# A change to a kernel

A Trainium2 kernel in raw Bass for eight cores. Each change is traced through the code before it is run; then its result is given, and at the end why.

## The inputs

From the reference program:

~~~python
D_MODEL = 1024
BATCH = 4
SEQ = 4096
DEPTH = 1
N_META = 16
CONV_WIDTH = D_MODEL
CONV_KERNEL = 31
POOL_WIDTH = D_MODEL
POOL_WINDOWS = (2, 4, 8, 16)
N_POOL_GROUPS = len(POOL_WINDOWS)
POOL_GROUP_DIM = POOL_WIDTH // N_POOL_GROUPS
N_BRANCHES = 2
D_FF = int(math.ceil(8 * D_MODEL / 3 / 256) * 256)
D_IN = 2 * CONV_WIDTH + POOL_WIDTH + N_BRANCHES * D_MODEL
RMS_EPS = 1e-6
LN_EPS = 1e-5
kernel_name = "hybrid_conv_pool_gated_encoder_block"
def setup_inputs(seed: int = 0) -> dict:
    key = jax.random.key(seed)
    ks = jax.random.split(key, 24)
    f32 = jnp.float32
    L, D = DEPTH, D_MODEL
    def nrm(k, shape, fan_in):
        return jax.random.normal(k, shape, f32) * (fan_in ** -0.5)
    def gain(k, shape):
        return 1.0 + 0.05 * jax.random.normal(k, shape, f32)
    return {
        "x": jax.random.normal(ks[0], (BATCH, SEQ, D), f32),
        "meta_tokens": jax.random.normal(ks[1], (N_META, D), f32),
        "g_mix": gain(ks[2], (L, D)),
        "w_in": nrm(ks[3], (L, D, D_IN), D),
        "b_gate": 0.02 * jax.random.normal(ks[4], (L, N_BRANCHES * D), f32),
        "w_dw": nrm(ks[5], (L, CONV_KERNEL, CONV_WIDTH), CONV_KERNEL),
        "b_dw": 0.02 * jax.random.normal(ks[6], (L, CONV_WIDTH), f32),
        "ln_g": gain(ks[7], (L, CONV_WIDTH)),
        "ln_b": 0.02 * jax.random.normal(ks[8], (L, CONV_WIDTH), f32),
        "w_conv_out": nrm(ks[9], (L, CONV_WIDTH, D), CONV_WIDTH),
        "w_pool": nrm(ks[10], (L, N_POOL_GROUPS, POOL_GROUP_DIM, POOL_GROUP_DIM), POOL_GROUP_DIM),
        "pool_scale": gain(ks[11], (L, POOL_WIDTH)),
        "w_pool_out": nrm(ks[12], (L, POOL_WIDTH, D), POOL_WIDTH),
        "w_o": nrm(ks[13], (L, D, D), D),
        "g_ffn": gain(ks[14], (L, D)),
        "w_ffn_gate": nrm(ks[15], (L, D, D_FF), D),
        "w_ffn_up": nrm(ks[16], (L, D, D_FF), D),
        "w_ffn_down": nrm(ks[17], (L, D_FF, D), D_FF),
        "g_final": gain(ks[18], (D,)),
    }
~~~

## The kernel

This version passes the check below.

~~~python
import numpy as np
import ml_dtypes
import concourse.bass as bass
import concourse.mybir as mybir
from concourse.bass_utils import run_bass_kernel_spmd
F32 = mybir.dt.float32
BF16 = mybir.dt.bfloat16
ALU = mybir.AluOpType
AF = mybir.ActivationFunctionType
D = 1024
KC = 8
SEQ = 4096
BATCH = 4
NMETA = 16
DFF = 2816
NFC = DFF // 128
NCORES = 8
TOK = 2048
TT = 1024
NT = TOK // TT
NB = TT // 512
HALO = 15
EXT = TT + 2 * HALO + 1
REPW = EXT - 3
EXTP = 1056
XROWS = TOK + 2 * HALO + 1
WINS = (2, 4, 8, 16)
RMS_EPS = 1e-6
LN_EPS = 1e-5
GRAN = 64
PSUM_G0 = 10_000_000
RING = 26
UNIT = 1024
PC_BGA, PC_BGB, PC_BDW, PC_LNG, PC_LNB, PC_PSC = 0, 8, 16, 24, 32, 40
PC_COLS = 48
P1_STEPS = ["v0", "v1", "p6", "v2", "c0", "p7", "v3", "c1", "w3", "p4", "v4", "c2", "p5", "v5", "c3", "w2",
            "p2", "v6", "c4", "p3", "v7", "c5", "w1", "p0", "c6", "p1", "c7", "w0"]
P2_STEPS = ["G0", "G1", "P0", "P1", "G2", "P2", "Y0.0", "Y1.0", "Y2.0", "Y0.1", "Y1.1", "Y2.1"]
for _c in range(3, KC):
    P2_STEPS += [f"G{_c}", f"P{_c}", f"Y{_c}.0", f"Y{_c}.1"]
def unit_order():
    names = []
    for st in P1_STEPS:
        c = st[1:]
        if st[0] == "v":
            names += [f"val{c}", f"gate{c}"]
        elif st[0] == "p":
            names.append(f"pool{c}")
        elif st[0] == "c":
            names.append(f"cl{c}")
        elif st[0] == "w":
            names.append(f"wp{c}")
    for st in P2_STEPS:
        c = st[1:].split(".")[0]
        if st[0] == "G":
            names += [f"gA{c}", f"gB{c}"]
        elif st[0] == "P":
            names.append(f"po{c}")
        elif st[0] == "Y" and f"co{c}" not in names:
            names.append(f"co{c}")
    names += [f"wo{k}" for k in range(KC)]
    for f in range(NFC):
        names += [f"fg{f}", f"fu{f}"]
    names += [f"fd{h}_{t}" for h in range(2) for t in range(NFC // 2)]
    return names
UNITS = unit_order()
NU = len(UNITS)
class Prod:
    def __init__(self, sem, inc):
        self.sem = sem
        self.inc = inc
        self.count = 0
class Rec(Prod):
    def __init__(self, name, sem, is_pe=False):
        super().__init__(sem, 1)
        self.name = name
        self.is_pe = is_pe
        self.ops = []
        self.waited = {}
class Sched:
    def __init__(self, nc):
        self.nc = nc
        self.bases = {}
        self.lw = {}
        self.rd = {}
        self.gcache = {}
    def gran(self, ap):
        name = ap.tensor.name
        if name not in self.bases:
            return ()
        key = (name, ap.offset, tuple(ap.ap), str(ap.dtype))
        g = self.gcache.get(key)
        if g is not None:
            return g
        base = self.bases[name]
        esz = mybir.dt.size(ap.dtype)
        dims = [(int(s), int(c)) for (s, c) in list(ap.ap)[1:]]
        if not dims:
            dims = [(1, 1)]
        ls, lc = dims[-1]
        outer = dims[:-1]
        span = ((lc - 1) * abs(ls) + 1) * esz if ls != 0 else esz
        offs = [int(ap.offset) * esz]
        for (s, c) in outer:
            if s == 0 or c == 1:
                continue
            offs = [o + i * s * esz for o in offs for i in range(c)]
        gs = set()
        for o in offs:
            lo = (base + o)
            hi = lo + span
            gs.update(range(lo // GRAN, (hi - 1) // GRAN + 1))
        g = frozenset(gs)
        self.gcache[key] = g
        return g
    def _deps(self, rg, wg, prod, val):
        deps = {}
        def upd(p, v):
            if deps.get(p, 0) < v:
                deps[p] = v
        lw, rd = self.lw, self.rd
        for g in rg:
            w = lw.get(g)
            if w is not None:
                upd(*w)
        for g in wg:
            w = lw.get(g)
            if w is not None:
                upd(*w)
            r = rd.get(g)
            if r:
                for p, v in r.items():
                    upd(p, v)
        for g in rg:
            r = rd.get(g)
            if r is None:
                rd[g] = {prod: val}
            else:
                r[prod] = val
        for g in wg:
            lw[g] = (prod, val)
            rd[g] = None
        return deps
    def _waits(self, rec, deps):
        for p, v in deps.items():
            if p is rec:
                if rec.is_pe:
                    continue
                assert v <= rec.count, "self-dependency on unsignaled op"
            if rec.waited.get(p, 0) >= v:
                continue
            rec.waited[p] = v
            rec.ops.append(("wait", p.sem, v))
    def _sets(self, reads, writes, xr, xw):
        rg = set(xr)
        for a in reads:
            rg.update(self.gran(a))
        wg = set(xw)
        for a in writes:
            wg.update(self.gran(a))
        return rg, wg
    def op(self, rec, fn, reads, writes, signal=True, xr=(), xw=()):
        rg, wg = self._sets(reads, writes, xr, xw)
        deps = self._deps(rg, wg, rec, rec.count + 1)
        self._waits(rec, deps)
        rec.ops.append(("ins", fn, signal))
        if signal:
            rec.count += 1
    def dma(self, rec, dsem, out_ap, in_ap, xr=(), xw=(), val=None):
        rg, wg = self._sets([in_ap], [out_ap], xr, xw)
        if val is None:
            val = dsem.count + 16
        deps = self._deps(rg, wg, dsem, val)
        self._waits(rec, deps)
        rec.ops.append(("dma", out_ap, in_ap, dsem.sem))
        dsem.count += 16
    def wait_prod(self, rec, prod):
        if prod.count > 0 and rec.waited.get(prod, 0) < prod.count:
            rec.waited[prod] = prod.count
            rec.ops.append(("wait", prod.sem, prod.count))
def replay(e, rec):
    for o in rec.ops:
        if o[0] == "wait":
            e.wait_ge(o[1], o[2])
        elif o[0] == "ins":
            r = o[1](e)
            if o[2]:
                r.then_inc(rec.sem, 1)
        else:
            e.dma_start(out=o[1], in_=o[2]).then_inc(o[3], 16)
def build_nc():
    nc = bass.Bass("TRN2", target_bir_lowering=False)
    S = Sched(nc)
    xe = nc.dram_tensor("xe", [XROWS, D], F32, kind="ExternalInput")
    wst = nc.dram_tensor("wst", [NU, 128, UNIT], F32, kind="ExternalInput")
    pc_d = nc.dram_tensor("pc", [128, PC_COLS], F32, kind="ExternalInput")
    gb_d = nc.dram_tensor("gb", [128, 3 * D], F32, kind="ExternalInput")
    id_d = nc.dram_tensor("ident", [128, 128], BF16, kind="ExternalInput")
    ic_d = nc.dram_tensor("invc", [128, 32], F32, kind="ExternalInput")
    out_d = nc.dram_tensor("out", [TOK, D], F32, kind="ExternalOutput")
    base0 = (nc.sbuf_base + 63) // 64 * 64
    top = nc.sbuf_top
    def alloc_at(name, shape, dt, off):
        t = nc.alloc_sbuf_tensor_at(name, list(shape), dt, offset=off)
        S.bases[t.name] = off
        return t
    class Area:
        def __init__(self, start, end):
            self.cur = start
            self.end = end
        def get(self, name, shape, dt):
            size = int(np.prod(shape[1:])) * mybir.dt.size(dt)
            off = self.cur
            self.cur += (size + 63) // 64 * 64
            assert self.cur <= self.end, (name, self.cur, self.end)
            return alloc_at(name, shape, dt, off)
    fix = Area(base0, top)
    ring = [fix.get(f"wr{i}", [128, UNIT], BF16) for i in range(RING)]
    uT = fix.get("uT", [128, KC, EXTP], BF16)
    gb = fix.get("gb_s", [128, 3, D], F32)
    pc = fix.get("pc_s", [128, PC_COLS], F32)
    ident = fix.get("ident_s", [128, 128], BF16)
    ones = fix.get("ones_s", [128, 128], F32)
    nhalf = fix.get("nhalf_s", [128, 16], F32)
    lnst = fix.get("lnst", [128, 32], F32)
    invc = fix.get("invc_s", [128, 32], F32)
    NST = 12
    stats = fix.get("stats", [128, NST, 16], F32)
    tmp8 = fix.get("tmp8", [128, 16], F32)
    R0 = fix.cur
    ff = Area(R0, top)
    h1 = [ff.get(f"h1_{s}", [128, D], F32) for s in range(8)]
    vT = ff.get("vT", [128, KC, TT], BF16)
    f_start = ff.cur
    fT = ff.get("fT", [128, NFC, TT], BF16)
    f_end = ff.cur
    sgf = [ff.get(f"sgf{i}", [128, 512], F32) for i in range(2)]
    s_end = ff.cur
    xt = [ff.get(f"xt{i}", [128, D], F32) for i in range(3)]
    ub = [ff.get(f"ub{i}", [128, D], BF16) for i in range(2)]
    sqj = ff.get("sqj", [128, D], BF16)
    m0 = Area(R0, f_start)
    d_sb = m0.get("d_sb", [128, KC, NB, 512], F32)
    m2T = m0.get("m2T", [128, KC, TT], BF16)
    actT = alloc_at("actT", [128, KC, NB, 1024], BF16, R0)
    m1 = Area(f_start, f_end)
    aT = [m1.get(f"aT{i}", [128, EXTP], BF16) for i in range(3)]
    rep = [m1.get(f"rep{i}", [128, 4, EXTP], BF16) for i in range(2)]
    mT = [m1.get(f"mT{i}", [128, 2, TT], BF16) for i in range(2)]
    s1 = m1.get("s1", [128, EXTP], F32)
    s2 = m1.get("s2", [128, EXTP], F32)
    psb = m1.get("psb", [128, EXTP], F32)
    m1b = Area(f_end, s_end)
    sg = [m1b.get(f"sg{i}", [128, 512], F32) for i in range(2)]
    m1c = Area(s_end, s_end + 12288)
    acc_s = m1c.get("acc_s", [128, NB, 512], F32)
    acc_q = m1c.get("acc_q", [128, NB, 512], F32)
    sq = [m1c.get(f"sq{i}", [128, 512], F32) for i in range(2)]
    m2 = Area(f_start, s_end)
    mergedT = m2.get("mergedT", [128, KC, TT], BF16)
    sgA = [m2.get(f"sgA{i}", [128, 512], F32) for i in range(6)]
    sgB = [m2.get(f"sgB{i}", [128, 512], F32) for i in range(6)]
    tn = [m2.get(f"tn{i}", [128, 512], F32) for i in range(4)]
    psum = []
    for i in range(8):
        t = nc.alloc_psum_tensor(f"ps{i}", [128, 512], F32)
        S.bases[t.name] = PSUM_G0 * GRAN + i * 2048
        psum.append(t)
    psum_bf = [p.bitcast(BF16) for p in psum]
    bank = [0]
    def nb():
        b = bank[0]
        bank[0] = (b + 1) % 8
        return b
    def sem(name):
        return nc.alloc_semaphore(name)
    PE = Rec("pe", sem("s_pe"), is_pe=True)
    ACT = Rec("act", sem("s_act"))
    DVE = Rec("dve", sem("s_dve"))
    POOL = Rec("pool", sem("s_pool"))
    SP = Rec("sp", sem("s_sp"))
    gb_sem = [Prod(sem(f"d_gb{i}"), 16) for i in range(3)]
    cst = [Prod(sem(f"d_cst{i}"), 16) for i in range(3)]
    ring_sem = [Prod(sem(f"d_wr{i}"), 16) for i in range(RING)]
    xt_sem = [Prod(sem(f"d_xt{i}"), 16) for i in range(3)]
    xh_sem = [Prod(sem(f"d_xh{i}"), 16) for i in range(8)]
    out_sem = [Prod(sem(f"d_out{i}"), 16) for i in range(8)]
    rep_sem = [Prod(sem(f"d_rep{i}"), 16) for i in range(2)]
    def pcc(col, c):
        return pc[:, col + c:col + c + 1]
    seq = [n for _ in range(NT) for n in range(NU)]
    wstate = {"next": 0, "li": 0, "freed": 0}
    def unit_cols(n):
        return 512 if UNITS[n].startswith("wp") else UNIT
    def load_next():
        li = wstate["next"]
        n = seq[li]
        w = unit_cols(n)
        S.dma(POOL, ring_sem[li % RING], ring[li % RING][:, 0:w], wst.ap()[n][:, 0:w])
        wstate["next"] = li + 1
    def prefetch(limit=None):
        end = min(len(seq), wstate["freed"] + RING)
        if limit is not None:
            end = min(end, wstate["next"] + limit)
        while wstate["next"] < end:
            load_next()
    def take(name):
        li = wstate["li"]
        assert UNITS[seq[li]] == name, (UNITS[seq[li]], name)
        assert li < wstate["next"], name
        wstate["li"] = li + 1
        return ring[li % RING]
    def rel(k=1):
        wstate["freed"] += k
        prefetch()
    stat_i = [0]
    def stat_slot():
        i = stat_i[0]
        stat_i[0] = (i + 1) % NST
        return stats[:, i, :]
    def mm(out, lhsT, rhs, start, stop, signal):
        S.op(PE, lambda e: e.matmul(out, lhsT=lhsT, rhs=rhs, start=start, stop=stop),
             [lhsT, rhs], [out], signal=signal)
    def mm8(bk, w, rhs_of, n, cc=0):
        for k in range(KC):
            mm(psum[bk][:, 0:n], w[:, k * 128:(k + 1) * 128], rhs_of(k), k == 0, k == KC - 1, k == KC - 1)
    def rms_rstd(src, n):
        st = stat_slot()
        ms, rs, me = st[0:n, 0:1], st[0:n, 1:2], st[0:n, 2:3]
        S.op(ACT, lambda e: e.activation(out=sqj[0:n, :], in_=src, func=AF.Square, scale=1.0 / 32.0, accum_out=ms),
             [src], [sqj[0:n, :], ms])
        S.op(DVE, lambda e: e.tensor_scalar(out=me, in0=ms, scalar1=RMS_EPS, scalar2=None, op0=ALU.add), [ms], [me])
        S.op(POOL, lambda e: e.tensor_tensor(out=rs, in0=me, in1=nhalf[0:n, 0:1], op=ALU.pow), [me, nhalf[0:n, 0:1]], [rs])
        return rs
    def norm_chain(src, n, gidx, q):
        norm_scale(src, n, gidx, q, rms_rstd(src, n))
    def norm_scale(src, n, gidx, q, rs):
        u = ub[q][0:n, :]
        g_ap = gb[0:n, gidx, :]
        S.op(DVE, lambda e: e.scalar_tensor_tensor(out=u, in0=src, scalar=rs, in1=g_ap, op0=ALU.mult, op1=ALU.mult),
             [src, rs, g_ap], [u])
    def norm_transpose(n, dstT, col0, q, eng=None):
        b = nb()
        pb = psum_bf[b]
        idn = ident[0:n, 0:n]
        for k in range(KC):
            o = pb[:, k * 128:k * 128 + n]
            i_ = ub[q][0:n, k * 128:(k + 1) * 128]
            S.op(PE, lambda e, o=o, i_=i_: e.transpose(out=o, in_=i_, identity=idn), [i_, idn], [o],
                 signal=(k == KC - 1))
        src3 = pb[:].rearrange("p (k c) -> p k c", k=KC)[:, :, 0:n]
        dst3 = dstT[:, :, col0:col0 + n]
        if eng is DVE:
            S.op(DVE, lambda e: e.tensor_copy(out=dst3, in_=src3), [src3], [dst3])
        else:
            S.op(ACT, lambda e: e.activation(out=dst3, in_=src3, func=AF.Copy), [src3], [dst3])
    SUBS = [(r, min(128, EXT - r)) for r in range(0, EXT, 128)]
    xbuf = {}
    def s0_load(i, idx):
        r, n = SUBS[idx]
        row0 = i * TT + r
        if i == 0 and idx < 8:
            buf, sm = h1[idx], xh_sem[idx]
        else:
            buf, sm = xt[idx % 3], xt_sem[idx % 3]
        xbuf[(i, idx)] = buf
        S.dma(SP, sm, buf[0:n, :], xe.ap()[row0:row0 + n, :])
    def s0_chain(i, idx):
        r, n = SUBS[idx]
        norm_chain(xbuf[(i, idx)][0:n, :], n, 0, idx % 2)
    def s0_transpose(i, idx, eng=None):
        r, n = SUBS[idx]
        norm_transpose(n, uT, r, idx % 2, eng)
    COLS = [(0, 352), (352, 352), (704, 351)]
    vg_w = {}
    i_tile = [0]
    def vg_block(c, bi):
        if bi == 0:
            vg_w[c] = (take(f"val{c}"), take(f"gate{c}"))
        wv, wg = vg_w[c]
        c0, n = COLS[bi]
        bv, bg = nb(), nb()
        mm8(bg, wg, lambda k: uT[:, k, c0:c0 + n], n)
        mm8(bv, wv, lambda k: uT[:, k, c0:c0 + n], n)
        sgo = sg[bi % 2][:, 0:n]
        pgi, pvi = psum[bg][:, 0:n], psum[bv][:, 0:n]
        ao = aT[c % 3][:, c0:c0 + n]
        S.op(ACT, lambda e: e.activation(out=sgo, in_=pgi, func=AF.Tanh, scale=0.5), [pgi], [sgo])
        S.op(DVE, lambda e: e.scalar_tensor_tensor(out=ao, in0=sgo, scalar=1.0, in1=pvi, op0=ALU.add, op1=ALU.mult),
             [pvi, sgo], [ao])
    def im2col(c):
        st = c % 2
        tot = rep_sem[st].count + 16 * 16
        for s_ in range(4):
            for j in range(4):
                o = rep[st][32 * s_:32 * s_ + 32, j, 0:REPW]
                i_ = aT[c % 3][32 * j:32 * j + 32, s_:s_ + REPW]
                S.dma(SP, rep_sem[st], o, i_, val=tot)
    def vg_done(c):
        rel(2)
        if c < 2 and (i_tile[0], c) != (0, 0):
            im2col(c)
    def conv(c):
        st = c % 2
        bia = pcc(PC_BDW, c)
        cl = take(f"cl{c}")
        for b in range(NB):
            bc = nb()
            for q in range(8):
                for j in range(4):
                    o = psum[bc][32 * j:32 * j + 32, :]
                    lt = cl[:, (j * 8 + q) * 32:(j * 8 + q + 1) * 32]
                    r_ = rep[st][:, j, b * 512 + 4 * q:b * 512 + 4 * q + 512]
                    S.op(PE, lambda e, o=o, lt=lt, r_=r_, q=q, j=j: e.matmul(
                        o, lhsT=lt, rhs=r_, start=(q == 0), stop=(q == 7), tile_position=(0, 32 * j)),
                        [lt, r_], [o], signal=(q == 7 and j == 3))
            dso, pci = d_sb[:, c, b, :], psum[bc][:]
            S.op(ACT, lambda e, dso=dso, pci=pci: e.activation(out=dso, in_=pci, func=AF.Identity, bias=bia, scale=0.5),
                 [pci, bia], [dso])
            sqo = acc_q[:, b, :] if c == 0 else sq[b][:]
            S.op(ACT, lambda e, dso=dso, sqo=sqo: e.activation(out=sqo, in_=dso, func=AF.Square), [dso], [sqo])
            if c > 0:
                a_s, a_q = acc_s[:, b, :], acc_q[:, b, :]
                p_s = d_sb[:, 0, b, :] if c == 1 else a_s
                S.op(DVE, lambda e, a_s=a_s, p_s=p_s, dso=dso: e.tensor_tensor(out=a_s, in0=p_s, in1=dso, op=ALU.add),
                     [p_s, dso], [a_s])
                S.op(DVE, lambda e, a_q=a_q, sqo=sqo: e.tensor_tensor(out=a_q, in0=a_q, in1=sqo, op=ALU.add),
                     [a_q, sqo], [a_q])
        rel(1)
        if c + 2 < KC:
            im2col(c + 2)
    def poolcols(i, c):
        wp = take(f"pool{c}")
        for (c0, n) in COLS:
            bp = nb()
            mm8(bp, wp, lambda k: uT[:, k, c0:c0 + n], n)
            po, pi_ = psb[:, c0:c0 + n], psum[bp][:, 0:n]
            S.op(ACT, lambda e, po=po, pi_=pi_: e.activation(out=po, in_=pi_, func=AF.Copy), [pi_], [po])
        rel(1)
        g = c // 2
        w = WINS[g]
        srcb, width = psb, EXT
        step, tgl = 1, 0
        while step < w:
            dstb = (s1, s2)[tgl]
            nw = width - step
            a0, a1, do = srcb[:, 0:nw], srcb[:, step:step + nw], dstb[:, 0:nw]
            S.op(DVE, lambda e, do=do, a0=a0, a1=a1: e.tensor_tensor(out=do, in0=a0, in1=a1, op=ALU.add), [a0, a1], [do])
            srcb, width = dstb, nw
            step *= 2
            tgl ^= 1
        off = HALO - w // 2
        Sw, pm = srcb[:, off:off + TT], psb[:, HALO:HALO + TT]
        mt = mT[g % 2]
        mo = mt[:, c % 2, :]
        S.op(DVE, lambda e: e.scalar_tensor_tensor(out=mo, in0=Sw, scalar=1.0 / w, in1=pm, op0=ALU.mult, op1=ALU.subtract),
             [Sw, pm], [mo])
        if i == NT - 1:
            Sw8 = srcb[:, off + TT - 8:off + TT]
            ic8 = invc[:, g * 8:(g + 1) * 8]
            p8 = psb[:, HALO + TT - 8:HALO + TT]
            t8 = tmp8[:, 0:8]
            mo8 = mt[:, c % 2, TT - 8:TT]
            S.op(DVE, lambda e: e.tensor_tensor(out=t8, in0=Sw8, in1=ic8, op=ALU.mult), [Sw8, ic8], [t8])
            S.op(DVE, lambda e: e.tensor_tensor(out=mo8, in0=t8, in1=p8, op=ALU.subtract), [t8, p8], [mo8])
    def wpool(g):
        wpl = take(f"wp{g}")
        mt = mT[g % 2]
        for b in range(NB):
            for jo in range(2):
                c = 2 * g + jo
                bw = nb()
                for k in range(2):
                    mm(psum[bw][:], wpl[:, k * 256 + jo * 128:k * 256 + jo * 128 + 128], mt[:, k, b * 512:(b + 1) * 512],
                       k == 0, k == 1, k == 1)
                m2o, pwi, sc = m2T[:, c, b * 512:(b + 1) * 512], psum[bw][:], pcc(PC_PSC, c)
                S.op(ACT, lambda e, m2o=m2o, pwi=pwi, sc=sc: e.activation(out=m2o, in_=pwi, func=AF.Identity, scale=sc),
                     [pwi, sc], [m2o])
        rel(1)
    def ln_sums(b):
        bk = nb()
        for w, acc in ((0, acc_s), (1, acc_q)):
            for j in range(4):
                o = psum[bk][:, w * 4 + j:w * 4 + j + 1]
                mm(o, acc[:, b, j * 128:j * 128 + 128], ones[:, 0:1], True, True, w == 1 and j == 3)
        mean4, msq4, rstd4 = (lnst[:, b * 16 + 4 * k:b * 16 + 4 * k + 4] for k in range(3))
        ps4, pq4 = psum[bk][:, 0:4], psum[bk][:, 4:8]
        S.op(DVE, lambda e: e.tensor_scalar(out=mean4, in0=ps4, scalar1=1.0 / D, scalar2=None, op0=ALU.mult), [ps4], [mean4])
        S.op(DVE, lambda e: e.tensor_tensor(out=msq4, in0=mean4, in1=mean4, op=ALU.mult), [mean4], [msq4])
        S.op(DVE, lambda e: e.scalar_tensor_tensor(out=msq4, in0=pq4, scalar=1.0 / D, in1=msq4, op0=ALU.mult, op1=ALU.subtract),
             [pq4, msq4], [msq4])
        S.op(DVE, lambda e: e.tensor_scalar(out=msq4, in0=msq4, scalar1=LN_EPS, scalar2=None, op0=ALU.add), [msq4], [msq4])
        S.op(POOL, lambda e: e.tensor_tensor(out=rstd4, in0=msq4, in1=nhalf[:, 0:4], op=ALU.pow), [msq4, nhalf[:]], [rstd4])
    def ln_spread(b, w):
        src = lnst[:, b * 16 + 8 * w:b * 16 + 8 * w + 4]
        dg = tn[w * 2 + b][:]
        o3 = dg.rearrange("p (j t) -> p j t", j=4)
        i0 = ident[:].unsqueeze(1).to_broadcast([128, 4, 128])
        i1 = src.unsqueeze(2).to_broadcast([128, 4, 128])
        S.op(DVE, lambda e: e.tensor_tensor(out=o3, in0=i0, in1=i1, op=ALU.mult), [ident[:], src], [dg])
    def ln_bcast(b, w):
        bm = nb()
        dg = tn[w * 2 + b][:]
        mm(psum[bm][:], ones[:], dg, True, True, True)
        dst, pmi = (acc_s, acc_q)[w][:, b, :], psum[bm][:]
        S.op(ACT, lambda e: e.activation(out=dst, in_=pmi, func=AF.Copy), [pmi], [dst])
    ti = [0]
    lnq = []
    def ln_chunk(c, b):
        mean, rstd = acc_s[:, b, :], acc_q[:, b, :]
        t = tn[ti[0] % 4][:]
        ti[0] += 1
        dso, ao = d_sb[:, c, b, :], actT[:, c, b, 0:512]
        lg, lb = pcc(PC_LNG, c), pcc(PC_LNB, c)
        S.op(DVE, lambda e: e.tensor_tensor(out=t, in0=dso, in1=mean, op=ALU.subtract), [dso, mean], [t])
        S.op(DVE, lambda e: e.tensor_tensor(out=t, in0=t, in1=rstd, op=ALU.mult), [t, rstd], [t])
        S.op(ACT, lambda e: e.activation(out=ao, in_=t, func=AF.Silu, bias=lb, scale=lg), [t, lg, lb], [ao])
    def ln_step():
        if lnq:
            c, b = lnq.pop(0)
            ln_chunk(c, b)
    def gates(c):
        wa, wb = take(f"gA{c}"), take(f"gB{c}")
        g = 0
        for b in range(NB):
            c0 = HALO + b * 512
            for w, dst, col in ((wa, sgA, PC_BGA), (wb, sgB, PC_BGB)):
                bk = nb()
                mm8(bk, w, lambda k: uT[:, k, c0:c0 + 512], 512)
                o, p_, bia = dst[(c % 3) * 2 + b][:], psum[bk][:], pcc(col, c)
                S.op(ACT, lambda e, o=o, p_=p_, bia=bia: e.activation(out=o, in_=p_, func=AF.Tanh, bias=bia, scale=0.5),
                     [p_, bia], [o])
                if c == 0 and g in (1, 2):
                    ln_sums(g - 1)
                if c == 1 and g == 0:
                    ln_spread(0, 0)
                    ln_spread(0, 1)
                    ln_bcast(0, 0)
                    ln_spread(1, 0)
                    ln_spread(1, 1)
                if c == 1 and g == 1:
                    ln_bcast(0, 1)
                    lnq.extend((k, 0) for k in range(KC))
                if c == 1 and g == 2:
                    ln_bcast(1, 0)
                if c == 1 and g == 3:
                    ln_bcast(1, 1)
                    lnq.extend((k, 1) for k in range(KC))
                ln_step()
                g += 1
        rel(2)
    def pool_out(c):
        w = take(f"po{c}")
        for b in range(NB):
            bk = nb()
            mm8(bk, w, lambda k: m2T[:, k, b * 512:(b + 1) * 512], 512)
            t, p_ = sgB[(c % 3) * 2 + b][:], psum[bk][:]
            S.op(DVE, lambda e, t=t, p_=p_: e.scalar_tensor_tensor(out=t, in0=t, scalar=1.0, in1=p_, op0=ALU.add, op1=ALU.mult),
                 [p_, t], [t])
            ln_step()
        rel(1)
    co_w = {}
    def conv_out(c, b):
        if b == 0:
            co_w[c] = take(f"co{c}")
        w = co_w[c]
        bk = nb()
        mm8(bk, w, lambda k: actT[:, k, b, 0:512], 512)
        ta, tb, p_ = sgA[(c % 3) * 2 + b][:], sgB[(c % 3) * 2 + b][:], psum[bk][:]
        mo = mergedT[:, c, b * 512:(b + 1) * 512]
        S.op(DVE, lambda e: e.scalar_tensor_tensor(out=ta, in0=ta, scalar=1.0, in1=p_, op0=ALU.add, op1=ALU.mult), [ta, p_], [ta])
        S.op(DVE, lambda e: e.tensor_tensor(out=mo, in0=ta, in1=tb, op=ALU.add), [ta, tb], [mo])
        ln_step()
    def xres_load(i, s):
        r0 = i * TT + HALO + s * 128
        S.dma(SP, xt_sem[s % 3], xt[s % 3][:], xe.ap()[r0:r0 + 128, :])
    def wo_tile(i, s, wos):
        for h in range(2):
            bo = nb()
            for k in range(KC):
                mm(psum[bo][:], mergedT[:, k, s * 128:(s + 1) * 128], wos[k][:, h * 512:(h + 1) * 512],
                   k == 0, k == KC - 1, k == KC - 1 or (h == 1 and s == 7))
            ho, xi, poi = h1[s][:, h * 512:(h + 1) * 512], xt[s % 3][:, h * 512:(h + 1) * 512], psum[bo][:]
            S.op(DVE, lambda e, ho=ho, xi=xi, poi=poi: e.scalar_tensor_tensor(out=ho, in0=poi, scalar=0.5, in1=xi,
                                                                              op0=ALU.mult, op1=ALU.add), [poi, xi], [ho])
        if s + 3 < 8:
            xres_load(i, s + 3)
    ff_w = {}
    fi = [0]
    def ffn(f, b):
        if b == 0:
            ff_w[f] = (take(f"fg{f}"), take(f"fu{f}"))
        wg, wu = ff_w[f]
        bg, bu = nb(), nb()
        mm8(bg, wg, lambda k: vT[:, k, b * 512:(b + 1) * 512], 512)
        mm8(bu, wu, lambda k: vT[:, k, b * 512:(b + 1) * 512], 512)
        so, pgi, pui = sgf[fi[0] % 2][:], psum[bg][:], psum[bu][:]
        fi[0] += 1
        fo = fT[:, f, b * 512:(b + 1) * 512]
        S.op(ACT, lambda e: e.activation(out=so, in_=pgi, func=AF.Silu), [pgi], [so])
        S.op(DVE, lambda e: e.tensor_tensor(out=fo, in0=pui, in1=so, op=ALU.mult), [pui, so], [fo])
        if b == NB - 1:
            rel(2)
    def down(i, h):
        wd = []
        for s in range(8):
            bd = nb()
            for jf in range(NFC):
                t, j = jf // 2, jf % 2
                if s == 0 and j == 0:
                    wd.append(take(f"fd{h}_{t}"))
                last_use = s == 7 and j == 1
                mm(psum[bd][:], fT[:, jf, s * 128:(s + 1) * 128], wd[t][:, j * 512:(j + 1) * 512],
                   jf == 0, jf == NFC - 1, jf == NFC - 1 or last_use)
                if last_use and h == 0:
                    rel(1)
            ho, pdi = h1[s][:, h * 512:(h + 1) * 512], psum[bd][:]
            S.op(DVE, lambda e, ho=ho, pdi=pdi: e.tensor_tensor(out=ho, in0=pdi, in1=ho, op=ALU.add), [pdi, ho], [ho])
            if h == 1:
                hs = h1[s][:]
                rs = rms_rstd(hs, 128)
                gf = gb[:, 2, :]
                S.op(DVE, lambda e, hs=hs, rs=rs: e.scalar_tensor_tensor(out=hs, in0=hs, scalar=rs, in1=gf,
                                                                         op0=ALU.mult, op1=ALU.mult), [hs, rs, gf], [hs])
                r0 = i * TT + s * 128
                S.dma(ACT, out_sem[s], out_d.ap()[r0:r0 + 128, :], hs)
        if h == 1:
            rel(NFC // 2)
    def run_p1(i, steps):
        for st in steps:
            k = int(st[1:])
            if st[0] == "v":
                for bi in range(3):
                    vg_block(k, bi)
                vg_done(k)
            elif st[0] == "p":
                poolcols(i, k)
            elif st[0] == "c":
                conv(k)
            else:
                wpool(k)
    s0_load(0, 0)
    S.dma(SP, cst[0], ident[:], id_d.ap())
    S.dma(SP, gb_sem[0], gb[:, 0, :], gb_d.ap()[:, 0:D])
    s0_load(0, 1)
    s0_load(0, 2)
    S.op(POOL, lambda e: e.memset(nhalf[:], -0.5), [], [nhalf[:]])
    S.op(POOL, lambda e: e.memset(ones[:], 1.0), [], [ones[:]])
    warm_i, warm_o = nhalf[:, 0:1], stats[:, 0, 3:4]
    S.op(ACT, lambda e: e.activation(out=warm_o, in_=warm_i, func=AF.Silu), [warm_i], [warm_o])
    s0_chain(0, 0)
    prefetch(2)
    s0_chain(0, 1)
    s0_load(0, 3)
    s0_load(0, 4)
    s0_load(0, 5)
    after = {2: ((0, 0),), 5: ((1, 0), (0, 1)), 8: ((0, 2), (1, 1), (1, 2))}
    for idx in range(9):
        s0_transpose(0, idx, DVE if idx % 2 else ACT)
        if idx + 2 < 9:
            s0_chain(0, idx + 2)
        if idx == 1:
            prefetch(2)
        if idx == 5:
            prefetch(4)
        if idx == 1:
            s0_load(0, 6)
            s0_load(0, 7)
            s0_load(0, 8)
            S.dma(SP, cst[1], pc[:], pc_d.ap())
        for c, bi in after.get(idx, ()):
            vg_block(c, bi)
            if (c, bi) == (0, 2):
                im2col(0)
    prefetch()
    for i in range(NT):
        i_tile[0] = i
        if i == 0:
            vg_done(0)
            vg_done(1)
        else:
            run_p1(i, P1_STEPS[:2])
        run_p1(i, P1_STEPS[2:])
        if i == 0:
            S.dma(SP, cst[2], invc[:], ic_d.ap())
            S.dma(SP, gb_sem[1], gb[:, 1, :], gb_d.ap()[:, D:2 * D])
            S.dma(SP, gb_sem[2], gb[:, 2, :], gb_d.ap()[:, 2 * D:3 * D])
        if i == 0:
            hb = pc[:, PC_BGA:PC_BGA + 16]
            S.op(DVE, lambda e: e.tensor_scalar(out=hb, in0=hb, scalar1=0.5, scalar2=None, op0=ALU.mult), [hb], [hb])
        for st in P2_STEPS:
            c = int(st[1])
            if st[0] == "G":
                gates(c)
            elif st[0] == "P":
                pool_out(c)
            else:
                conv_out(c, int(st[3]))
                if st[3] == "1":
                    rel(1)
            if st == "Y2.1":
                for s in range(3):
                    xres_load(i, s)
        assert not lnq
        wos = [take(f"wo{k}") for k in range(KC)]
        prs = None
        for s in range(8):
            wo_tile(i, s, wos)
            if s >= 1:
                norm_scale(h1[s - 1][:], 128, 1, (s - 1) % 2, prs)
            prs = rms_rstd(h1[s][:], 128)
            if s >= 2:
                norm_transpose(128, vT, (s - 2) * 128, s % 2)
        norm_scale(h1[7][:], 128, 1, 1, prs)
        rel(8)
        ffn(0, 0)
        ffn(1, 0)
        norm_transpose(128, vT, 6 * 128, 0)
        ffn(2, 0)
        norm_transpose(128, vT, 7 * 128, 1)
        ffn(0, 1)
        ffn(1, 1)
        ffn(2, 1)
        nxt = i + 1 < NT
        if nxt:
            s0_load(i + 1, 0)
            s0_load(i + 1, 1)
            s0_load(i + 1, 2)
            s0_chain(i + 1, 0)
        for f in range(3, NFC):
            ffn(f, 0)
            ffn(f, 1)
            idx = (f - 3) // 2
            if nxt and f % 2 == 0 and idx < 9:
                if idx + 1 < 9:
                    s0_chain(i + 1, idx + 1)
                s0_transpose(i + 1, idx)
                if idx + 3 < 9:
                    s0_load(i + 1, idx + 3)
        down(i, 0)
        down(i, 1)
    for q in range(8):
        S.wait_prod(ACT, out_sem[q])
    with nc.Block() as block:
        @block.tensor
        def _(e):
            replay(e, PE)
        @block.scalar
        def _(e):
            replay(e, ACT)
        @block.vector
        def _(e):
            replay(e, DVE)
        @block.gpsimd
        def _(e):
            replay(e, POOL)
        @block.sync
        def _(e):
            replay(e, SP)
    return nc
def _weight_units(inputs):
    f32 = np.float32
    def sl(w, c0):
        return np.asarray(w, f32)[0][:, c0:c0 + 128].reshape(KC, 128, 128).transpose(1, 0, 2).reshape(128, UNIT)
    where = {"val": ("w_in", 0), "gate": ("w_in", D), "pool": ("w_in", 2 * D), "gA": ("w_in", 3 * D), "gB": ("w_in", 4 * D),
             "po": ("w_pool_out", 0), "co": ("w_conv_out", 0), "fg": ("w_ffn_gate", 0), "fu": ("w_ffn_up", 0)}
    wst = np.zeros((NU, 128, UNIT), f32)
    wdw = np.asarray(inputs["w_dw"], f32)[0]
    wpad = np.concatenate([wdw, np.zeros((1, D), f32)], 0).reshape(8, 4, KC, 4, 32)
    for n, name in enumerate(UNITS):
        key = name.rstrip("0123456789")
        if name.startswith("fd"):
            h, t = (int(v) for v in name[2:].split("_"))
            rows = np.asarray(inputs["w_ffn_down"], f32)[0][256 * t:256 * t + 256, 512 * h:512 * h + 512]
            wst[n] = rows.reshape(2, 128, 512).transpose(1, 0, 2).reshape(128, UNIT)
            continue
        idx = int(name[len(key):])
        if key == "cl":
            blk = wpad[:, :, idx]
            for s_ in range(4):
                for ch in range(32):
                    wst[n].reshape(128, 4, 8, 32)[32 * s_ + ch, :, :, ch] = blk[:, s_, :, ch].T
        elif key == "wp":
            wst[n, :, 0:512] = np.asarray(inputs["w_pool"], f32)[0][idx].reshape(2, 128, 256).transpose(1, 0, 2).reshape(128, 512)
        elif key == "wo":
            wst[n] = np.asarray(inputs["w_o"], f32)[0][128 * idx:128 * idx + 128]
        else:
            w, c0 = where[key]
            wst[n] = sl(inputs[w], c0 + 128 * idx)
    return wst
def _host_inputs(inputs):
    f32 = np.float32
    x = np.asarray(inputs["x"], f32)
    meta = np.asarray(inputs["meta_tokens"], f32)
    def fm(v):
        return np.ascontiguousarray(np.asarray(v, f32).reshape(KC, 128).T)
    pc = np.zeros((128, PC_COLS), f32)
    bg = np.asarray(inputs["b_gate"], f32)[0]
    pc[:, PC_BGA:PC_BGA + 8] = fm(bg[:D])
    pc[:, PC_BGB:PC_BGB + 8] = fm(bg[D:])
    pc[:, PC_BDW:PC_BDW + 8] = fm(inputs["b_dw"][0])
    pc[:, PC_LNG:PC_LNG + 8] = fm(inputs["ln_g"][0])
    pc[:, PC_LNB:PC_LNB + 8] = fm(inputs["ln_b"][0])
    pc[:, PC_PSC:PC_PSC + 8] = fm(inputs["pool_scale"][0])
    gb = np.stack([np.asarray(inputs["g_mix"], f32)[0], np.asarray(inputs["g_ffn"], f32)[0],
                   np.asarray(inputs["g_final"], f32)], 0).reshape(1, 3 * D)
    gb = np.ascontiguousarray(np.broadcast_to(gb, (128, 3 * D)))
    ident = np.eye(128, dtype=ml_dtypes.bfloat16)
    T = SEQ + NMETA
    shared = {"wst": _weight_units(inputs), "pc": pc, "gb": gb, "ident": ident,}
    maps = []
    for core in range(NCORES):
        b, half = core // 2, core % 2
        xe = np.zeros((XROWS, D), f32)
        if half == 0:
            xe[0:HALO] = meta[NMETA - HALO:NMETA]
            xe[HALO:] = x[b, 0:TOK + HALO + 1]
        else:
            xe[0:HALO + TOK] = x[b, TOK - HALO:SEQ]
        invc = np.zeros((128, 32), f32)
        for g, w in enumerate(WINS):
            left = w // 2
            right = w - 1 - left
            for jj in range(8):
                if half == 0:
                    cnt = w
                else:
                    t = T - 8 + jj
                    cnt = min(t + right + 1, T) - max(t - left, 0)
                invc[:, g * 8 + jj] = 1.0 / cnt
        m = dict(shared)
        m["xe"] = xe
        m["invc"] = invc
        maps.append(m)
    return maps
_NC_CACHE = {}
def kernel(**inputs):
    maps = _host_inputs(inputs)
    if "nc" not in _NC_CACHE:
        _NC_CACHE["nc"] = build_nc()
    nc = _NC_CACHE["nc"]
    res = run_bass_kernel_spmd(nc, maps, core_ids=list(range(NCORES)))
    out = np.empty((BATCH, SEQ, D), np.float32)
    for core in range(NCORES):
        b, half = core // 2, core % 2
        out[b, half * TOK:(half + 1) * TOK] = res.results[core]["out"]
    return out
~~~

## The check

Each version is built for the chip and then run in the instruction-level simulator with its race detector on. The run must end, and the outputs must be finite and agree with the reference within bounds. A version can fail by a data race, a semaphore race, a deadlock, NaN or inf, wrong values, a read of memory that it has not written, or a refusal by the build. The simulator fills memory that was never written with NaN and refuses most reads of bytes that still belong to an earlier tile. The race detector takes semaphore waits and drains, with what follows from them, as order. Queue order serves between TensorE's matmuls and transposes, except in the row-tile case below; on another engine it does not order a compute instruction's write after an earlier compute instruction's read, whatever the distance. It also counts as data races, when nothing orders them, two engines on one PSUM bank and 32-partition quadrant, reads included; two matmuls from different row tiles of one tiling mode into one bank and quadrant; and two Pool instructions in which different Q7 cores both read or both write the same 16 partitions, the cores being counted from each operand's start partition. A wait on an engine's compute instruction covers its earlier compute instructions. Most reads of SBUF or PSUM bytes last written under another tensor's name are refused, padding included.

## Change 1, to the kernel above

~~~diff
--- before.py
+++ after.py
@@ -222,12 +222,14 @@
     ident = fix.get("ident_s", [128, 128], BF16)
     ones = fix.get("ones_s", [128, 128], F32)
     nhalf = fix.get("nhalf_s", [128, 16], F32)
+    hsum = fix.get("hsum", [128, 8, 16], F32)
     lnst = fix.get("lnst", [128, 32], F32)
     invc = fix.get("invc_s", [128, 32], F32)
     NST = 12
     stats = fix.get("stats", [128, NST, 16], F32)
     tmp8 = fix.get("tmp8", [128, 16], F32)
     R0 = fix.cur
+    NUB = 4
     ff = Area(R0, top)
     h1 = [ff.get(f"h1_{s}", [128, D], F32) for s in range(8)]
     vT = ff.get("vT", [128, KC, TT], BF16)
@@ -237,7 +239,7 @@
     sgf = [ff.get(f"sgf{i}", [128, 512], F32) for i in range(2)]
     s_end = ff.cur
     xt = [ff.get(f"xt{i}", [128, D], F32) for i in range(3)]
-    ub = [ff.get(f"ub{i}", [128, D], BF16) for i in range(2)]
+    ub = [ff.get(f"ub{i}", [128, D], BF16) for i in range(NUB)]
     sqj = ff.get("sqj", [128, D], BF16)
     m0 = Area(R0, f_start)
     d_sb = m0.get("d_sb", [128, KC, NB, 512], F32)
@@ -284,8 +286,9 @@
     ring_sem = [Prod(sem(f"d_wr{i}"), 16) for i in range(RING)]
     xt_sem = [Prod(sem(f"d_xt{i}"), 16) for i in range(3)]
     xh_sem = [Prod(sem(f"d_xh{i}"), 16) for i in range(8)]
-    out_sem = [Prod(sem(f"d_out{i}"), 16) for i in range(8)]
-    rep_sem = [Prod(sem(f"d_rep{i}"), 16) for i in range(2)]
+    out_sem = [Prod(sem(f"d_out{i}"), 16) for i in range(9)]
+    rep_sem = [[Prod(sem(f"d_rep{i}_{k}"), 16) for i in range(2)] for k in range(2)]
+    xp_sem = [Prod(sem(f"d_xp{i}"), 16) for i in range(9)]
     def pcc(col, c):
         return pc[:, col + c:col + c + 1]
     seq = [n for _ in range(NT) for n in range(NU)]
@@ -356,24 +359,25 @@
             S.op(ACT, lambda e: e.activation(out=dst3, in_=src3, func=AF.Copy), [src3], [dst3])
     SUBS = [(r, min(128, EXT - r)) for r in range(0, EXT, 128)]
     xbuf = {}
-    def s0_load(i, idx):
+    def s0_load(i, idx, eng=None):
         r, n = SUBS[idx]
         row0 = i * TT + r
         if i == 0 and idx < 8:
             buf, sm = h1[idx], xh_sem[idx]
         else:
             buf, sm = xt[idx % 3], xt_sem[idx % 3]
+        if eng is POOL:
+            sm = xp_sem[idx]
         xbuf[(i, idx)] = buf
-        S.dma(SP, sm, buf[0:n, :], xe.ap()[row0:row0 + n, :])
+        S.dma(eng or SP, sm, buf[0:n, :], xe.ap()[row0:row0 + n, :])
     def s0_chain(i, idx):
         r, n = SUBS[idx]
-        norm_chain(xbuf[(i, idx)][0:n, :], n, 0, idx % 2)
+        norm_chain(xbuf[(i, idx)][0:n, :], n, 0, idx % NUB)
     def s0_transpose(i, idx, eng=None):
         r, n = SUBS[idx]
-        norm_transpose(n, uT, r, idx % 2, eng)
+        norm_transpose(n, uT, r, idx % NUB, eng)
     COLS = [(0, 352), (352, 352), (704, 351)]
     vg_w = {}
-    i_tile = [0]
     def vg_block(c, bi):
         if bi == 0:
             vg_w[c] = (take(f"val{c}"), take(f"gate{c}"))
@@ -390,20 +394,22 @@
              [pvi, sgo], [ao])
     def im2col(c):
         st = c % 2
-        tot = rep_sem[st].count + 16 * 16
+        tots = [rep_sem[k][st].count + 8 * 16 for k in range(2)]
         for s_ in range(4):
             for j in range(4):
                 o = rep[st][32 * s_:32 * s_ + 32, j, 0:REPW]
                 i_ = aT[c % 3][32 * j:32 * j + 32, s_:s_ + REPW]
-                S.dma(SP, rep_sem[st], o, i_, val=tot)
+                S.dma((POOL, SP)[s_ % 2], rep_sem[s_ % 2][st], o, i_, val=tots[s_ % 2])
     def vg_done(c):
         rel(2)
-        if c < 2 and (i_tile[0], c) != (0, 0):
+        if c < 2:
             im2col(c)
     def conv(c):
         st = c % 2
         bia = pcc(PC_BDW, c)
         cl = take(f"cl{c}")
+        for k in range(2):
+            S.wait_prod(PE, rep_sem[k][st])
         for b in range(NB):
             bc = nb()
             for q in range(8):
@@ -519,6 +525,15 @@
         if lnq:
             c, b = lnq.pop(0)
             ln_chunk(c, b)
+    ln_plan = {
+        (0, 0): (lambda: ln_sums(0),),
+        (0, 1): (lambda: ln_sums(1),),
+        (0, 2): (lambda: ln_spread(0, 0), lambda: ln_spread(0, 1)),
+        (0, 3): (lambda: ln_bcast(0, 0), lambda: ln_spread(1, 0), lambda: ln_spread(1, 1)),
+        (1, 0): (lambda: ln_bcast(0, 1), lambda: lnq.extend((k, 0) for k in range(KC))),
+        (1, 1): (lambda: ln_bcast(1, 0),),
+        (1, 2): (lambda: ln_bcast(1, 1), lambda: lnq.extend((k, 1) for k in range(KC))),
+    }
     def gates(c):
         wa, wb = take(f"gA{c}"), take(f"gB{c}")
         g = 0
@@ -530,22 +545,8 @@
                 o, p_, bia = dst[(c % 3) * 2 + b][:], psum[bk][:], pcc(col, c)
                 S.op(ACT, lambda e, o=o, p_=p_, bia=bia: e.activation(out=o, in_=p_, func=AF.Tanh, bias=bia, scale=0.5),
                      [p_, bia], [o])
-                if c == 0 and g in (1, 2):
-                    ln_sums(g - 1)
-                if c == 1 and g == 0:
-                    ln_spread(0, 0)
-                    ln_spread(0, 1)
-                    ln_bcast(0, 0)
-                    ln_spread(1, 0)
-                    ln_spread(1, 1)
-                if c == 1 and g == 1:
-                    ln_bcast(0, 1)
-                    lnq.extend((k, 0) for k in range(KC))
-                if c == 1 and g == 2:
-                    ln_bcast(1, 0)
-                if c == 1 and g == 3:
-                    ln_bcast(1, 1)
-                    lnq.extend((k, 1) for k in range(KC))
+                for fn in ln_plan.get((c, g), ()):
+                    fn()
                 ln_step()
                 g += 1
         rel(2)
@@ -616,14 +617,25 @@
                     rel(1)
             ho, pdi = h1[s][:, h * 512:(h + 1) * 512], psum[bd][:]
             S.op(DVE, lambda e, ho=ho, pdi=pdi: e.tensor_tensor(out=ho, in0=pdi, in1=ho, op=ALU.add), [pdi, ho], [ho])
+            sh = hsum[:, s, h:h + 1]
+            S.op(ACT, lambda e, ho=ho, sh=sh: e.activation(out=sqj[:, 0:512], in_=ho, func=AF.Square, scale=1.0 / 32.0,
+                                                           accum_out=sh), [ho], [sqj[:, 0:512], sh])
             if h == 1:
-                hs = h1[s][:]
-                rs = rms_rstd(hs, 128)
-                gf = gb[:, 2, :]
-                S.op(DVE, lambda e, hs=hs, rs=rs: e.scalar_tensor_tensor(out=hs, in0=hs, scalar=rs, in1=gf,
-                                                                         op0=ALU.mult, op1=ALU.mult), [hs, rs, gf], [hs])
+                st = stat_slot()
+                me, rs = st[:, 0:1], st[:, 1:2]
+                s0_, s1_ = hsum[:, s, 0:1], hsum[:, s, 1:2]
+                S.op(DVE, lambda e, me=me, s0_=s0_, s1_=s1_: e.scalar_tensor_tensor(
+                    out=me, in0=s0_, scalar=RMS_EPS, in1=s1_, op0=ALU.add, op1=ALU.add), [s0_, s1_], [me])
+                S.op(POOL, lambda e, me=me, rs=rs: e.tensor_tensor(out=rs, in0=me, in1=nhalf[:, 0:1], op=ALU.pow),
+                     [me, nhalf[:, 0:1]], [rs])
                 r0 = i * TT + s * 128
-                S.dma(ACT, out_sem[s], out_d.ap()[r0:r0 + 128, :], hs)
+                parts = 2 if (s == 7 and i == NT - 1) else 1
+                w_ = D // parts
+                for p_ in range(parts):
+                    hs, gf = h1[s][:, p_ * w_:(p_ + 1) * w_], gb[:, 2, p_ * w_:(p_ + 1) * w_]
+                    S.op(DVE, lambda e, hs=hs, rs=rs, gf=gf: e.scalar_tensor_tensor(out=hs, in0=hs, scalar=rs, in1=gf,
+                                                                                    op0=ALU.mult, op1=ALU.mult), [hs, rs, gf], [hs])
+                    S.dma((ACT, SP)[p_], (out_sem[s], out_sem[8])[p_], out_d.ap()[r0:r0 + 128, p_ * w_:(p_ + 1) * w_], hs)
         if h == 1:
             rel(NFC // 2)
     def run_p1(i, steps):
@@ -648,36 +660,34 @@
     S.op(POOL, lambda e: e.memset(ones[:], 1.0), [], [ones[:]])
     warm_i, warm_o = nhalf[:, 0:1], stats[:, 0, 3:4]
     S.op(ACT, lambda e: e.activation(out=warm_o, in_=warm_i, func=AF.Silu), [warm_i], [warm_o])
+    prefetch(2)
     s0_chain(0, 0)
+    s0_chain(0, 1)
+    s0_load(0, 3, POOL)
+    s0_load(0, 4, POOL)
+    s0_load(0, 5, POOL)
+    S.dma(SP, cst[1], pc[:], pc_d.ap())
+    s0_chain(0, 2)
     prefetch(2)
-    s0_chain(0, 1)
-    s0_load(0, 3)
-    s0_load(0, 4)
-    s0_load(0, 5)
+    s0_load(0, 6, POOL)
+    s0_load(0, 7, POOL)
+    s0_load(0, 8, POOL)
     after = {2: ((0, 0),), 5: ((1, 0), (0, 1)), 8: ((0, 2), (1, 1), (1, 2))}
     for idx in range(9):
         s0_transpose(0, idx, DVE if idx % 2 else ACT)
-        if idx + 2 < 9:
-            s0_chain(0, idx + 2)
-        if idx == 1:
-            prefetch(2)
-        if idx == 5:
-            prefetch(4)
-        if idx == 1:
-            s0_load(0, 6)
-            s0_load(0, 7)
-            s0_load(0, 8)
-            S.dma(SP, cst[1], pc[:], pc_d.ap())
+        if idx + 3 < 9:
+            s0_chain(0, idx + 3)
+        if idx >= 4:
+            prefetch(1)
         for c, bi in after.get(idx, ()):
             vg_block(c, bi)
             if (c, bi) == (0, 2):
                 im2col(0)
-    prefetch()
     for i in range(NT):
-        i_tile[0] = i
         if i == 0:
-            vg_done(0)
-            vg_done(1)
+            rel(2)
+            im2col(1)
+            rel(2)
         else:
             run_p1(i, P1_STEPS[:2])
         run_p1(i, P1_STEPS[2:])
@@ -707,17 +717,17 @@
         for s in range(8):
             wo_tile(i, s, wos)
             if s >= 1:
-                norm_scale(h1[s - 1][:], 128, 1, (s - 1) % 2, prs)
+                norm_scale(h1[s - 1][:], 128, 1, (s - 1) % NUB, prs)
             prs = rms_rstd(h1[s][:], 128)
             if s >= 2:
-                norm_transpose(128, vT, (s - 2) * 128, s % 2)
-        norm_scale(h1[7][:], 128, 1, 1, prs)
+                norm_transpose(128, vT, (s - 2) * 128, (s - 2) % NUB)
+        norm_scale(h1[7][:], 128, 1, 7 % NUB, prs)
         rel(8)
         ffn(0, 0)
         ffn(1, 0)
-        norm_transpose(128, vT, 6 * 128, 0)
+        norm_transpose(128, vT, 6 * 128, 6 % NUB)
         ffn(2, 0)
-        norm_transpose(128, vT, 7 * 128, 1)
+        norm_transpose(128, vT, 7 * 128, 7 % NUB)
         ffn(0, 1)
         ffn(1, 1)
         ffn(2, 1)
@@ -739,7 +749,7 @@
                     s0_load(i + 1, idx + 3)
         down(i, 0)
         down(i, 1)
-    for q in range(8):
+    for q in range(9):
         S.wait_prod(ACT, out_sem[q])
     with nc.Block() as block:
         @block.tensor
~~~

### Trace

1. The diff, in order.
   - `hsum` [128,8,16] F32 is added to `fix`.
   - `NUB = 4` gives `ub` four slots.
   - `out_sem` grows to 9, `rep_sem` becomes two families of two, and `xp_sem` gets 9.
   - `s0_load` gains an engine argument. `s0_chain` and `s0_transpose` use `idx % NUB`. `i_tile` goes.
   - `im2col` splits its 16 DMAs: even `s_` on POOL with `rep_sem[0]`, odd `s_` on SP with `rep_sem[1]`.
   - `conv` adds two `wait_prod(PE, rep_sem[k][st])`.
   - `ln_plan` moves the layer-norm steps earlier.
   - `down` sums squares per half into `hsum` and splits the last store.
   - The prologue is reordered, `norm_*` slots use NUB, and the tail waits on 9 semaphores.

2. Space. `fix` = 53248+16896+12288+192+256+512+64+512+128+128+768+64 = 85056 bytes. `ff` = 32768+16384+45056+4096+12288+8192+2048 = 120832. The sum is 205888, against about 212992 (208 KiB) usable, 7104 bytes below it before `sbuf_base`, whose value is not printed. The growth is 4608 bytes. No refusal follows from the printed lines.

3. `ub` with four slots: chain idx+3 is emitted after transpose idx, so slots 0..3 hold idx..idx+3. Chain 4 writes slot 0 after transpose 0 was emitted, and `[src, rs, g_ap], [u]` records the write-after-read on PE. In the `wo` loop, scale s-1 and transpose s-2 use their own index modulo 4, and the tail uses 6%4 and 7%4. The slots agree.

4. Prologue units: `prefetch(2)` twice gives val0, gate0, val1, gate1 before idx 2 and idx 5 take them. From idx 4 one more unit comes per trip, and the `rel(2)` calls load the rest. `assert li < wstate["next"]` holds. xt loads by POOL use `xp_sem[idx]`, one per load, and `_deps` records the producer.

5. `ln_plan`: `ln_sums(0)` at (0,0), spreads at (0,2) and (0,3), broadcasts from (0,3) to (1,2). Chunks take `tn[0]` at (1,0), `tn[1]` at (1,1) after `ln_bcast(1, 0)` read it, `tn[2]` at (1,2), and `tn[3]` at (1,3) after `ln_bcast(1, 1)` read it. Before `Y0.0` the pops are 4+2+2+4+2 = 14, at least the 8 of b=0. Before `Y0.1` all 16 are popped. Sixteen per tile keeps `ti % 4` at 0 for tile 1. This order is sound.

6. `down`: `hsum[:, s, h:h+1]` is written by ACT for both halves before DVE reads both at h == 1, and each slot has its own 64-byte granule, so the recorded wait on ACT covers it. `me` and `rs` are written before POOL and DVE read them. Splitting the last row uses disjoint columns and `out_sem[8]`, which the final loop waits on.

7. `im2col`: what does the tracker see for partition slices? `gran` drops only the partition dimension's step, by `list(ap.ap)[1:]`, and starts from `offs = [int(ap.offset) * esz]`. If the offset held no partition term, the s_=1, j=0 DMA would meet the granules that s_=0, j=0 had just marked with `val=tot`. The old SP queue would then wait for all 16 DMAs before issuing its fifth, and hang. The starting version passes, so the offset is flat, partition times row plus element, matching the Trainium skill's SBUF page on flat access-pattern indexing.

8. The consequence: `rep[st][32:64, j, :]` lands 32 × 8448 = 270336 bytes above the tensor's base in granule space. The conv read `rep[st][:, j, ...]` starts at partition 0 and marks only the real granules. Only the s_=0 writes therefore meet conv's reads. Slices 1, 2 and 3 have granules which no matmul touches.

9. Read-after-write: conv sees only `rep_sem[0]` through s_=0. The new `S.wait_prod(PE, rep_sem[k][st])` adds the other family, count 128 for c=0, 1 and 256 for c=2, 3. At conv(c) emission, `im2col(c)` is already counted and `im2col(c + 2)` is not. That direction is covered.

10. Write-after-read: what stops `im2col(2)` from overwriting `rep[0]` while conv(0) reads it? Previously all 16 DMAs went to SP, and the first four (s_=0) put a wait on PE's conv(0) reads into that queue. The other twelve were issued behind that wait. Now s_=0 and s_=2 are on POOL, so the PE wait goes into `POOL.ops`. SP gets only s_=1 and s_=3.

11. SP's waits for `im2col(2)`, s_=1, j=0, out = `rep[0][32:64, 0, 0:1052]`, in = `aT[2][0:32, 1:1053]`:
    - the read side finds the last writer of `aT[2]`, DVE's `vg_block(2, ...)`;
    - the write side finds `(rep_sem[1][0], 128)`, the earlier `im2col(0)` batch, and no reader.

    No wait on PE is emitted. Could granules alias to supply one? The shifted `rep[0]` address is about base0+410880, while the largest shifted `aT` start (96 × 2112) stays near base0+341000, and PSUM granules start far higher. None meets.

12. Does an indirect order exist? DVE's `aT[2]` write waits on PE's `v2` matmuls and on `im2col` readers of that slot. `P1_STEPS` has "v2" before "c0", so those matmuls precede conv(0) on PE and say nothing of its completion. The `rep_sem[1][0]` wait at 128 is what conv(0) itself waits on to begin. So when conv(0) is free to start reading partitions 32–63 and 96–127 of `rep[0]`, SP is free to write them as soon as `aT[2]` is done.

13. The later trips repeat it: `im2col(3)` against conv(1) ("v3" before "c1"), up to `im2col(7)` against conv(5) ("v7" before "c5"). In tile 1, `vg_done(0)` and `vg_done(1)` come after much other work. POOL's s_=2 slices stay behind POOL's s_=0 waits, so they are safe.

14. No cyclic wait arises: every wait refers to an earlier-emitted operation, and the totals marked by `tots` are all issued within the same call without a self-wait, because the slices' granules differ.

15. Weighing: the SP half of `im2col(c + 2)` writes `rep[c % 2]` with no order after conv(c)'s matmul reads, in tile 0 already at c = 0. The missing edge exists on every schedule, so a race detector that takes waits and drains, with what follows from them, as order should report it. Wrong values in the convolution could follow too, but the unordered access comes first. The forecast is a data race between SP's DMA and TensorE reads of `rep`.

Verdict before the run: it fails with a data race (chance of passing: 4 in 100).

### Result

The version failed with a data race.

~~~text
RaceCondition: Single-core race (core 0)
WRITE(rep0_106) without proper synchronization with prior op READ(rep0_106) which is PE instruction #241, but this WRITE is only synchronized with PE instructions through #240. The current op is SDMA packets on HWDGE queue of SP (qSPDynamicHW) engines 0,1,2,3,4,5,6,7,8,9,10,11,12,13,14,15 (#22 on engine 0).
Prior Instruction I-409 :  PE Matmult out=[dt.float32@ps6_set:[[512, 32], [1, 512]]] in=[dt.bfloat16@rep0_106_set:[[4224, 128], [1, 512]], dt.bfloat16@wr7_50_set:[[1024, 128], [1, 32]]] start_tensor_calc=True stop_tensor_calc=False tile_size=(128, 32) tile_position=(0, 0) 
Current Instruction I-10936 :  SP DMACopy out=[dt.bfloat16@rep0_106_set+135168:[[4224, 32], [1, 1052]]] in=[dt.bfloat16@aT2_105_set+1:[[1056, 32], [1, 1052]]] queue=qSPDynamicHW mode=Copy oob_is_err=True cce_op=AluOpType.bypass single_packet=False ant_dge_precooked=False  update:S[d_rep0_1]+=16
~~~

## Trying a fix

Step 11 found this: the WRITE is `im2col(2)`'s first SP slice, rep0+135168 being 32 × 4224 elements and aT2+1 being s_=1. The READ is `conv(0)`'s first matmul, PE #241, with `cl0` in wr7; SP's order reaches only #240.

~~~diff
--- before.py
+++ after.py
@@ -396,4 +396,5 @@
         st = c % 2
         tots = [rep_sem[k][st].count + 8 * 16 for k in range(2)]
+        S.wait_prod(SP, PE)
         for s_ in range(4):
             for j in range(4):
~~~

At each `im2col(c + 2)` call `PE.count` includes conv(c)'s last signaled matmul, so SP's slices follow every read of that slot. In tile 1 the same wait covers the `down` matmuls that read `fT` in those bytes. It counts only matmuls already emitted, so no cycle arises, and it takes no space. POOL keeps its s_=0 waits. The risk left is a separate fault in the reordered prologue or layer-norm steps, which recounting did not show. Chance of passing: 90 in 100.

The patched version passed the check.

The run confirms that SP's wait on PE closes the race and brings no deadlock; nothing was run on a chip. It cures the fault. Each `im2col(c + 2)` call ends `conv(c)`, so `PE.count` asks for no more than that convolution, and the split over POOL and SP stays. Another place to mend is `gran`: it still books partition slices away from their bytes, and POOL's s_=2 DMAs still lean on the s_=0 waits.

## Why change 1 failed

The check takes waits, with what follows from them, as order, so each queue that overwrites `rep` needs a wait that places its writes after the matmuls that read it, either on PE itself or on something that follows those matmuls. In the first kernel the s_=0 DMAs carried it for all 16 on SP. On a chip the DMA could overwrite operands mid-convolution (not run): the Trainium skill's architecture page calls unsynchronised access to the same memory a real hazard.

The trace in hindsight. Steps 7, 8, 10 and 11 decided it.

One slip, step 12: "waits on PE's `v2` matmuls and on `im2col` readers of that slot". In tile 0 `aT[2]` has no earlier `im2col` reader, since `im2col(2)` is its first; only the PE wait holds there. The conclusion stands: 72 transposes and 96 + 24 + 48 matmuls make 240 PE instructions before conv(0), the last of them v2's. Step 4's "xt loads by POOL" is also loose: of the six loads given to POOL, idx 3 to 7 fill `h1` and only idx 8 fills `xt`, though each does use its own `xp_sem[idx]`; nothing rests on it.

Step 13 gives tile 1 only "much other work". There the order is real: `im2col(0)` and `im2col(1)` wait for DVE's writes of `aT`, which wait for matmuls that PE runs after tile 0's `down`.

The recounted sizes (85056, 120832, 205888), granule addresses and the 14 pops agree. The +135168 settles step 7's inference that offsets are flat. The later pairs of step 13 follow from the code but are not named by the message. Step 2 left `sbuf_base` unseen.

To carry over. When DMAs that shared one queue are split over two, list for each new queue which waits it receives itself and what follows from them. If a home-made dependency tracker is in use, check that partition-sliced writes map to the same keys as full-tensor reads.
